# A change to a kernel

A Trainium2 kernel in Tile. Each change is traced through the code before it is run; then its result is given, and at the end why.

## The inputs

From the reference program:

~~~python
D_MODEL = 1024
BATCH = 1
SEQ = 2048
DEPTH = 1
DEC_BATCH = 8
DEC_SEQ = 4
PAST_LEN = 2048
PAGE_SIZE = 128
HEAD_DIM = 64
CONV_W = D_MODEL // 4
ATTN_W = D_MODEL // 2
MEM_W = D_MODEL // 4
ATTN_HEADS = ATTN_W // HEAD_DIM
MEM_HEADS = MEM_W // HEAD_DIM
CONV_GROUPS = CONV_W // HEAD_DIM
D_MIX = CONV_W + ATTN_W + MEM_W
CONV_WIDTH = 3
N_MEM = 256
DILATED_CONFIGS = ((128, 1), (512, 4), (2048, 16))
WINDOW_MAX = 2048
ATTN_BLOCK = 128
ALIBI_MAX = 8.0
RMS_EPS = 1e-6
SPLITS = (CONV_W, CONV_W, CONV_W, ATTN_W, ATTN_W, ATTN_W, MEM_W, D_MIX)
D_IN = sum(SPLITS)
kernel_name = "hymba_conv_dilated_alibi_memxattn_step"
F32 = jnp.float32
_drawn_inputs = setup_inputs
def setup_inputs(seed: int = 0) -> dict:
    key = jax.random.key(seed)
    ks = jax.random.split(key, 20)
    n_buf = min(WINDOW_MAX, PAST_LEN)
    nrm = jax.random.normal
    return {
        "x_prompt": nrm(ks[0], (BATCH, SEQ, D_MODEL), F32),
        "x_sample": nrm(ks[1], (DEC_BATCH, DEC_SEQ, D_MODEL), F32),
        "mem_prompt": nrm(ks[2], (BATCH, N_MEM, D_MODEL), F32),
        "cache_win_k": nrm(ks[3], (DEPTH, DEC_BATCH, n_buf, ATTN_HEADS, HEAD_DIM), F32),
        "cache_win_v": nrm(ks[4], (DEPTH, DEC_BATCH, n_buf, ATTN_HEADS, HEAD_DIM), F32),
        "cache_conv": nrm(ks[5], (DEPTH, DEC_BATCH, CONV_WIDTH - 1, CONV_W), F32),
        "cache_mem_k": nrm(ks[6], (DEPTH, DEC_BATCH, N_MEM, MEM_HEADS, HEAD_DIM), F32),
        "cache_mem_v": nrm(ks[7], (DEPTH, DEC_BATCH, N_MEM, MEM_HEADS, HEAD_DIM), F32),
        "g_in": 1.0 + 0.02 * nrm(ks[8], (DEPTH, D_MODEL), F32),
        "w_in": nrm(ks[9], (DEPTH, D_MODEL, D_IN), F32) * D_MODEL ** -0.5,
        "conv_w": nrm(ks[10], (DEPTH, CONV_WIDTH, CONV_W), F32) * CONV_WIDTH ** -0.5,
        "g_mem": 1.0 + 0.02 * nrm(ks[11], (DEPTH, D_MODEL), F32),
        "w_mem_kv": nrm(ks[12], (DEPTH, D_MODEL, 2 * MEM_W), F32) * D_MODEL ** -0.5,
        "w_out": nrm(ks[13], (DEPTH, D_MIX, D_MODEL), F32) * D_MIX ** -0.5,
        "g_final": 1.0 + 0.02 * nrm(ks[14], (D_MODEL,), F32),
    }
def setup_inputs(seed=0):
    import zlib
    import numpy as np
    out = dict(_drawn_inputs(seed))
    spreads = {}
    factors = {'g_mem': 8.025, 'g_final': 8.259}
    for name, (base, spread) in spreads.items():
        noise = np.random.default_rng([zlib.crc32(name.encode()), seed]).standard_normal(out[name].shape)
        drawn = base * np.exp(spread * noise) if base else spread * noise
        out[name] = __import__('jax').numpy.asarray(drawn.astype(out[name].dtype))
    for name, factor in factors.items():
        out[name] = (out[name] * factor).astype(out[name].dtype)
    return out
~~~

## The kernel

This version passes the check below. Parts that the changes do not touch are left out, as marked.

~~~python
from contextlib import ExitStack, contextmanager, nullcontext
import concourse.bass as bass
import concourse.tile as tile
from concourse import mybir
from concourse.masks import make_identity
from concourse._compat import with_exitstack
F = mybir.dt.float32
R = mybir.dt.float32r
BF = mybir.dt.bfloat16
I32 = mybir.dt.int32
AF = mybir.ActivationFunctionType
OP = mybir.AluOpType
AX = mybir.AxisListType
PSUM = bass.MemoryType.PSUM
DRAM = bass.MemoryType.DRAM
D = 1024
T = 2048
NS = 32
NR = T + NS
H = 8
HM = 4
# ... lines 22 to 27 stand in the diff
def ap_of(x, off, dims):
    return bass.AP(tensor=x.tensor, offset=x.offset + off, ap=dims)
def sample_attention(tc, stack, env):
    nc = tc.nc
    psP, psT, dqs, dmix = (env[k] for k in ("psA", "psQ", "dqs", "dmix"))
    ident, ones, pi, pf = (env[k] for k in ("ident", "ones", "pi", "pf"))
    ck, cv, cmk, cmv, s_k, s_v = (env[k] for k in ("ck", "cv", "cmk", "cmv", "s_k", "s_v"))
    sp = stack.enter_context(tc.tile_pool(name="smp", bufs=1, side="right", reuse_waits="tile"))
    def bits(name, shift, mask):
        t = sp.tile([128, 1], I32, name=name + "_i")
        o = sp.tile([128, 1], F, name=name)
        nc.vector.tensor_scalar(t, pi, shift, mask, op0=OP.arith_shift_right, op1=OP.bitwise_and)
        nc.vector.tensor_copy(o, t)
        return o
    def line(name, n, pattern):
        t = sp.tile([128, n], F, name=name)
        nc.gpsimd.iota(t, pattern=pattern, base=0, channel_multiplier=0, allow_small_or_imprecise_dtypes=True)
        return t
    j4 = line("j4", 4, [[1, 4]])
    dts = sp.tile([128, 4, 4], F, name="dts")
    tm = sp.tile([128, 4], F, name="tm")
    dj = sp.tile([128, 4], F, name="dj")
    nc.vector.tensor_scalar(dj, j4, pf, None, op0=OP.subtract)
    nc.vector.tensor_scalar(tm, dj, 0.0, BIG, op0=OP.is_gt, op1=OP.mult)
    nc.vector.scalar_tensor_tensor(dts[:, 0], dj, 128.0, tm, op0=OP.add, op1=OP.add)
    nc.vector.memset(tm, 0.0)
    nc.vector.tensor_scalar(tm, tm, pf, -4.0, op0=OP.add, op1=OP.mult)
    nc.vector.tensor_scalar(dts[:, 1], tm, 512.0, None, op0=OP.add)
    nc.vector.tensor_scalar(dts[:, 2], tm, 4.0, 2048.0, op0=OP.mult, op1=OP.add)
    ip = bits("ip", 0, 3)
    bp = bits("bp", 2, 31)
    nc.vector.tensor_scalar(dj, j4, ip, None, op0=OP.subtract)
    nc.vector.tensor_scalar(tm, dj, 0.0, BIG, op0=OP.is_lt, op1=OP.mult)
    nc.vector.tensor_add(dts[:, 3], dj, tm)
    mult = sp.tile([128, 4], F, name="mult")
    nc.vector.tensor_scalar(tm, dj, 0.0, None, op0=OP.is_ge)
    nc.vector.tensor_scalar(mult, dj, 0.0, 2.0, op0=OP.is_equal, op1=OP.mult)
    nc.vector.tensor_add(mult, mult, tm)
    bt = sp.tile([128, 4, 4, 8], F, name="bt")
    for h in range(H):
        nc.vector.tensor_scalar(bt[:, :, :, h], dts, -SLOPE[h], None, op0=OP.mult)
    other = line("other", 8, [[1, 8]])
    nc.vector.tensor_scalar(other, other, bp, -BIG, op0=OP.not_equal, op1=OP.mult)
# ... lines 71 to 73 left out
    nc.vector.tensor_scalar(hcol, hcol, hp, None, op0=OP.is_equal)
    sel = line("sel", 16, [[1, 16]])
    nc.vector.tensor_scalar(sel, sel, bjp, None, op0=OP.is_equal)
# ... lines 77 to 84 left out
    turn = [0]
    @contextmanager
    def pool():
        with tc.tile_pool(name="smpx", bufs=1, side="right", reuse_waits="tile") as p:
# ... lines 89 to 100 left out
    def attend(sc, nset, items_of, width, row0, mul):
        Rm = sp.tile([128, 8, 32], F, name="sR")
# ... lines 103 to 105 left out
        pt = psT.tile([128, 4, 128], F, name="qk")
        for hf in range(2):
# ... lines 108 to 110 left out
        pb = psT.tile([128, 4, 128], F, name="qk")
        for hf in range(2):
# ... lines 113 to 124 left out
        pl = psT.tile([128, 4, 128], F, name="qk")
        for hf in range(2):
# ... lines 127 to 130 left out
        for hf in range(2):
            po = psP.tile([128, 1024], F, name="acc")
# ... lines 133 to 145 left out
            pc = psT.tile([128, 4, 128], F, name="qk")
            nch = width // 128
            for cc in range(nch):
                nc.tensor.matmul(pc[:, cc, 0:16], om[:, cc * 128:(cc + 1) * 128], sel, start=(cc == 0), stop=True,
                                 skip_group_check=True)
# ... lines 151 to 235 left out
def tile_step(ctx, tc, x_prompt, x_sample, mem_prompt, ck, cv, cconv, cmk, cmv, g_in, w_in, conv_w,
# ... lines 237 to 239 left out
    cp = ctx.enter_context(tc.tile_pool(name="consts", bufs=1))
    dr = ctx.enter_context(tc.tile_pool(name="scratch", bufs=1, space=DRAM))
    psR = ctx.enter_context(tc.tile_pool(name="psR", bufs=1, space=PSUM))
    class Ring:
        def __init__(self, ids):
            self.ids, self.n = ids, 0
        def tile(self, shape, dtype, name=None):
            self.n += 1
            t = psR.tile([128, 512], dtype, name="b%d" % self.ids[self.n % len(self.ids)])
            if len(shape) == 3:
                return t.rearrange("p (a b) -> p a b", a=shape[1])
            if len(shape) == 4:
                return t.rearrange("p (a b c) -> p a b c", a=shape[1], b=shape[2])
            return t
    psP, psQ, psT = Ring((0, 1)), Ring((2, 3)), Ring((4, 5))
    psA = ctx.enter_context(tc.tile_pool(name="psA", bufs=1, space=PSUM))
# ... lines 256 to 262 left out
    dmix = dr.tile([1024, NR], F, name="dmix")
    dqs = dr.tile([NS, 768], F, name="dqs")
    ident = cp.tile([128, 128], F, name="ident")
# ... lines 266 to 275 left out
    memv = cp.tile([128, 2, HM * 64], F, name="memv")
# ... lines 277 to 291 left out
    def load_w(src, c0, lo_eng):
        hi = wp.tile([128, 8, 128], R, name="whi")
        lo = wp.tile([128, 8, 128], R, name="wlo")
        for a in range(0, 8, 4):
            raw = wp.tile([128, 4, 128], F, name="wraw")
# ... lines 297 to 306 left out
    NA = T // 2 + NS
    GROUPS = [("A", 0, 384), ("A", 384, 384), ("A", 768, 288), ("B", 0, 512), ("B", 512, 512)]
    hT = {}
# ... lines 310 to 324 left out
        for _ in proj_steps(*args):
# ... lines 326 to 352 left out
    hA = ctx.enter_context(tc.tile_pool(name="rowsA", bufs=1))
    hA2 = p0.enter_context(tc.tile_pool(name="rowsA2", bufs=1))
    wp = p0.enter_context(tc.tile_pool(name="weights", bufs=2))
    hT["A"] = [(hA2 if i else hA).tile([128, 2, 8, n], R, name="hA%d" % i) for i, n in enumerate((384, 384, NA - 768))]
    with ExitStack() as p1:
        hB = p1.enter_context(tc.tile_pool(name="rowsB", bufs=1, side="right"))
        hT["B"] = [hB.tile([128, 8, 1024], R, name="hB_" + s) for s in ("hi", "lo")]
        with ExitStack() as pv:
            wv = pv.enter_context(tc.tile_pool(name="wv", bufs=1, side="right"))
            wk = pv.enter_context(tc.tile_pool(name="work1", bufs=2, side="right"))
            def first_rms(xt):
                sq = wk.tile([128, D], BF, name="sq", bufs=1)
                parts = [wk.tile([128, 1], F, name="ss") for _ in range(2)]
                for k in range(2):
                    sl = slice(k * 512, (k + 1) * 512)
# ... lines 368 to 375 left out
            def norm_t(src, n, gt, hs, c0):
# ... lines 377 to 382 left out
                for k in range(2 if src is None else 1):
                    sl = slice(k * 512, (k + 1) * 512) if src is None else slice(0, D)
                    nc.vector.scalar_tensor_tensor(xt[:n, sl], xt[:n, sl], ss[:n], gt[:n, sl], op0=OP.mult, op1=OP.mult)
                hi, lo = hs
                for a in range(0, 8, 4):
                    pt = psT.tile([128, 4, 128], F, name="pt")
# ... lines 389 to 402 left out
            def values(rb, half, c0):
                if rb == 16:
                    c0 = NA - 128
                (hh, hl), p = rows_at(half, c0)
                ps = psP.tile([128, 512], F, name="pp")
                mm3(ps, lambda d: hh[:, d, p:p + 128], lambda d: hl[:, d, p:p + 128], lambda d: wvh[:, d], lambda d: wvl[:, d])
                vt = wk.tile([128, 512], F, name="vt", bufs=1)
                if rb < 16:
                    nc.vector.tensor_copy(vt, ps)
                    nc.sync.dma_start(pv_r[rb], vt)
                else:
                    nc.vector.tensor_copy(vt[96:], ps[96:])
                    nc.sync.dma_start(s_v[0].rearrange("b s h e -> (b s) (h e)"), vt[96:])
            r0 = rows(0)
            for i in range(4):
                raw = f32(wp.tile([128, 8, 128], R, name=("whi", "wlo")[i % 2])).rearrange("p (a b) c -> p a (b c)", a=2)
# ... lines 419 to 424 left out
            def memory():
# ... lines 426 to 430 left out
                for ct in range(4):
# ... lines 432 to 438 left out
                    if ct < 2:
                        mh, ml = mt[:, 256:512], mt[:, 512:768]
# ... lines 441 to 444 left out
                    pt = psT.tile([128, 4, 128], F, name="pt")
# ... lines 446 to 452 left out
                    dst = (p_mk if ct < 2 else p_mv)[0, 0].rearrange("(a p) h e -> p a (h e)", p=128)
# ... lines 454 to 468 left out
        zw = p0.enter_context(tc.tile_pool(name="zw", bufs=2, reuse_waits="tile"))
        kw = p1.enter_context(tc.tile_pool(name="kw", bufs=1, side="right", reuse_waits="tile"))
        def q_out(pr, qraw):
            for q in range(4):
                part = qraw[:, 512 * q:512 * q + 512]
                hi = zw.tile([128, 512], R, name="ehi")
                lo = zw.tile([128, 512], R, name="elo")
# ... lines 476 to 481 left out
            pt = psT.tile([128, 4, 128], F, name="pt")
# ... lines 483 to 507 left out
        def k_out(pr, kraw):
            for q in range(4):
                part = kraw[:, 512 * q:512 * q + 512]
                hi = zw.tile([128, 512], R, name="ehi")
                lo = zw.tile([128, 512], R, name="elo")
# ... lines 513 to 517 left out
                pt = psT.tile([128, 4, 128], F, name="pt")
# ... lines 519 to 524 left out
            pt = psT.tile([128, 4, 128], F, name="pt")
# ... lines 526 to 549 left out
        for c in range(2):
# ... lines 551 to 566 left out
            nc.vector.tensor_scalar(y[:, :T], u[:, :T], w[2], None, op0=OP.mult)
            def tap(k, yo, ui):
                nc.vector.scalar_tensor_tensor(yo, ui, w[k], yo, op0=OP.mult, op1=OP.add)
            tap(1, y[:, 128:T], u[:, :T - 128])
            tap(0, y[:, 256:T], u[:, :T - 256])
# ... lines 572 to 575 left out
            pt = psT.tile([128, 4, 128], F, name="pt")
            nc.tensor.transpose(pt[:, 0, :16], ccs[:, c * 128:(c + 1) * 128], ident[:16, :16])
            nc.vector.tensor_copy(us[:, :, 0:2], pt[:, 0, :16].rearrange("p (b k) -> p b k", k=2))
            nc.vector.tensor_copy(us[:, :, 2:6], u[:, T:].rearrange("p (b k) -> p b k", k=4))
            ys = y[:, T:].rearrange("p (b k) -> p b k", k=4)
            nc.vector.tensor_scalar(ys, us[:, :, 2:6], w[2], None, op0=OP.mult)
# ... lines 582 to 586 left out
            nc.vector.tensor_copy(uc[:, 17:18], u[:, T - 1:T])
            pt = psT.tile([128, 4, 128], F, name="pt")
            nc.tensor.transpose(pt[:18, 0], uc, ident)
            un = kw.tile([18, 128], F, name="un")
            nc.scalar.activation(un, pt[:18, 0], AF.Copy)
            nc.sync.dma_start(s_cv[0].rearrange("b k c -> (b k) c")[:, c * 128:(c + 1) * 128], un[:16])
            nc.sync.dma_start(p_cv[0, 0][:, c * 128:(c + 1) * 128], un[16:18])
            def ev_cb(ps, half, o, n):
                for a, cc, m in split_cols(half, o, n):
                    nc.vector.tensor_mul(y[:, cc:cc + m], y[:, cc:cc + m], ps[:, a:a + m])
                for a, cc, m in split_cols(half, o, n):
                    nc.sync.dma_start(dmix[c * 128:(c + 1) * 128, cc:cc + m], y[:, cc:cc + m])
# ... lines 599 to 604 left out
            return proj_steps(wcol, W0["z"] + ct * 128, lambda ps, half, o, n: ev_z(ps, half, o, n, ct), halves, nc.gpsimd,
                              wz if ct >= 6 else None)
        wz = {}
        for ct in range(8):
            for _ in z_proj(ct, "AB" if ct < 8 - ZL else "B"):
                pass
        env = dict(locals())
        with tc.high_priority(1700):
            sample_attention(tc, p1, env)
    def z_last():
        steps = [z_proj(ct, "A") for ct in range(8 - ZL, 8)]
        for g in range(3):
            for x in steps:
                next(x)
                yield
            if g == 0:
                units[1].load_qk()
    p2 = ctx.enter_context(ExitStack())
    wk = p2.enter_context(tc.tile_pool(name="work2", bufs=2, side="right", reuse_waits="tile"))
# ... lines 624 to 629 stand in the diff
        def tile(self, shape, dtype, name=None):
            if name in ("ks", "qh", "ql"):
                i = ("ks", "qh", "ql").index(name)
                return hT["A"][0].rearrange("p s c n -> p (s c n)")[:, T * i:T * i + T]
# ... lines 634 to 642 stand in the diff
        return qh, ql
    parts_ = [None, None]
    dmax = [dr.tile([64, 32], F, name="dmax%d" % i) for i in range(2)]
    psQ, psT = Ring((2, 3, 4)), Ring((5,))
    class Maxima:
        def __init__(self, turn, Rm, n):
            if parts_[turn] is None:
                parts_[turn] = keys[turn].tile([128, 64, 5], F, name="mparts")
                nc.gpsimd.memset(parts_[turn], -BIG)
            self.parts, self.Rm, self.n, self.d = parts_[turn], Rm, n, dmax[turn]
        def add(self, out, scores):
            nc.vector.tensor_reduce(out, scores, axis=AX.X, op=OP.max, apply_transpose=True)
        def finish(self, half):
            sl = slice(32 * half, 32 * half + 32)
            m = wk.tile([128, 32], F, name="mx")
            nc.vector.tensor_reduce(m, self.parts[:, sl, 0:self.n], axis=AX.X, op=OP.max)
            pt = psT.tile([128, 4, 128], F, name="pt")
            nc.tensor.transpose(pt[:32, 0], m, ident)
            mc = wk.tile([32, 32], F, name="mc")
            nc.vector.tensor_reduce(mc, pt[:32, 0].rearrange("p (q c) -> p c q", q=4), axis=AX.X, op=OP.max)
            nc.sync.dma_start(self.d[sl], mc)
            nc.sync.dma_start(self.Rm[:, 1024 * half:1024 * half + 1024], ap_of(self.d, 1024 * half, [[0, 128], [1, 1024]]))
    class Sums:
        def __init__(self):
            self.ps = psP.tile([128, 4, 128], F, name="pp")
            self.first = [True] * 4
        def add(self, g, c0, n, weights, last=False):
            out = self.ps.rearrange("p a b -> p (a b)")[32 * g:32 * g + 32, c0:c0 + n]
            if weights.ndim == 3:
                out = out.rearrange("p (x y) -> p x y", y=weights.shape[2])
            nc.tensor.matmul(out, ones32, weights, start=self.first[g], stop=last, skip_group_check=True)
            self.first[g] = False
# ... lines 675 to 677 left out
    def finish_head(o_sb, sums, row, at):
        rx = wk.tile([128, 16, 64], F, name="rx", bufs=1)
        ls = rx[:, 0:8].rearrange("p (a b) c -> p a (b c)", a=4)
        with tc.high_priority(700):
            nc.scalar.activation(ls.rearrange("p a (J b) -> p a J b", b=8),
                                 sums.ps.rearrange("p x y -> p (x y)").rearrange("p (J a b) -> p a J b", a=4, b=8), AF.Copy)
        yield at
        pt = psP.tile([128, 4, 128], F, name="pp")
        for a in range(4):
            nc.tensor.transpose(pt[:, a], ls[:, a], ident)
        rl = wk.tile([128, 16], F, name="rl")
        with tc.high_priority(700):
            nc.vector.reciprocal(rl.rearrange("p (a g) -> p a g", g=4), pt[:, :, 0::32])
            mark["spread"] = nc.scalar.activation(rx, rl.unsqueeze(2).to_broadcast([128, 16, 64]), AF.Copy)
        for k in range(2):
            yield at + 0.24 + 0.04 * k
            pb = psP.tile([128, 4, 128], F, name="pp")
            for i in range(4):
                c = 8 * k + 2 * i
                nc.tensor.transpose(pb[:, i], rx[:, c:c + 2].rearrange("p a e -> p (a e)"), ident)
            nc.vector.tensor_mul(o_sb[:, 4 * k:4 * k + 4], o_sb[:, 4 * k:4 * k + 4], pb)
        for g in range(2):
            dst = dmix[row:row + 64, :T].rearrange("p (r g b) -> p g r b", g=2, b=128)[:, g]
            nc.sync.dma_start(dst, o_sb[g * 64:(g + 1) * 64])
    def qk(out, keys, a, b):
        nc.tensor.matmul(out, keys, a, start=True, stop=False)
        nc.tensor.matmul(out, keys, b, start=False, stop=True)
    def biased(S, dt, sl, ps):
        nc.vector.scalar_tensor_tensor(S, dt, sl, ps, op0=OP.mult, op1=OP.add)
    class Head:
        def __init__(self, h, turn):
            self.h, self.turn, self.kr = h, turn, None
        def load_qk(self):
            h, kp = self.h, keys[self.turn]
            self.ks = kp.tile([128, T], R, name="ks")
            nc.sync.dma_start(f32(self.ks[0:64]), dk_hi[h * 64:(h + 1) * 64])
            nc.sync.dma_start(f32(self.ks[64:128]), dk_lo[h * 64:(h + 1) * 64])
            self.q = q_load(h * 64, self.turn)
        def load_v(self):
            vp = vals[self.turn]
            v1 = vp.tile([128, 16, 64], F, name="v1")
            v2 = vp.tile([128, 4, 4, 64], F, name="v2")
            v3 = vp.tile([128, 16, 64], F, name="v3")
            vsrc = p_v[0, 0, :, self.h, :]
            nc.sync.dma_start(v3, vsrc.rearrange("(b r) e -> b r e", r=16))
            for r4 in range(4):
                nc.sync.dma_start(v2[:, r4], vsrc.rearrange("(j k r) e -> r k j e", r=4, k=128)[r4])
            nc.sync.dma_start(v1, vsrc.rearrange("(j k) e -> k j e", k=128))
            self.v = v1, v2, v3
        def regroup(self, d, parts):
            if self.kr is None:
                self.kr = keys[self.turn].tile([128, T], R, name="kr")
# ... lines 730 to 732 left out
        def scores(self):
            sl = -SLOPE[self.h]
            kp, vp = keys[self.turn], vals[self.turn]
            ks, (qh, ql) = self.ks, self.q
            kr = self.kr
            qh4 = qh.rearrange("p (r u) -> p r u", r=4)
            ql4 = ql.rearrange("p (r u) -> p r u", r=4)
            Rm = vp.tile([128, T], F, name="Rm")
            S3 = vp.tile([128, 4, 16, 32], F, name="S3")
            SS = vp.tile([128, 16, 4, 2, 32], F, name="SS")
            self.Rm, self.S1, self.S2, self.S3 = Rm, SS, [], S3
            mx = self.mx = Maxima(self.turn, Rm, 5)
            parts = mx.parts.rearrange("p (r J) s -> p r J s", r=4)
            d3 = dt3.rearrange("p (J b) -> p J b", b=8)
            for rp in range(8):
                r4, a0 = rp // 2, 2 * (rp % 2)
                ps = psQ.tile([128, 2, 256], F, name="qk")
# ... lines 750 to 760 left out
            for jq in range(4):
                S = SS[:, 4 * jq:4 * jq + 4]
                for jp in range(2):
                    ps = psQ.tile([128, 2, 256], F, name="qk").rearrange("p j (r J c) -> p j r J c", r=4, J=2)
# ... lines 765 to 782 left out
            for r4 in range(4):
                S = vp.tile([128, 4, 8, 32], F, name="S", bufs=4)
                self.S2.append(S)
                for jp in range(2):
                    ps = psQ.tile([128, 2, 256], F, name="qk").rearrange("p j (J c) -> p j J c", c=32)
# ... lines 788 to 804 left out
        def values(self):
            S1, S2, S3 = self.S1, self.S2, self.S3
            mr = self.Rm.rearrange("p (r J c) -> p r J c", r=4, c=32)
            v1, v2, v3 = self.v
            po = psA.tile([128, 2, 512], F, name="acc")
            po4 = po.rearrange("p R (J a b) -> p R a J b", a=4, b=8)
            sums = Sums()
# ... lines 812 to 815 left out
            def weights2(r4):
                S = S2[r4]
# ... lines 818 to 829 left out
            self.mx.finish(1)
            weights3(1)
            for r4 in range(2, 4):
                weights2(r4)
            for jq in range(4):
                S = S1[:, 4 * jq:4 * jq + 4]
# ... lines 836 to 838 left out
                nc.gpsimd.tensor_sub(S[:, :, :, 0], S[:, :, :, 0], own)
                nc.gpsimd.tensor_sub(S[:, :n, :, 1], S[:, :n, :, 1], nxt)
                w = nc.scalar.activation(S[:, :n], S[:, :n], AF.Exp)
                if jq == 1:
                    mark["weights"] = w
                if n < 4:
                    nc.scalar.activation(S[:, 3, :, 0], S[:, 3, :, 0], AF.Exp)
            def products2(rh):
                for j in range(4):
                    n = 256 if j < 3 else 128
                    for g in range(2):
                        r4 = 2 * rh + g
                        pv(rh, g, po[:, rh, 128 * j:128 * j + n], v2[:, r4, j], S2[r4][:, j, 0:n // 32].rearrange("p J c -> p (J c)"))
            def products3(rh):
                for a in range(4):
                    for g in range(2):
                        r = 4 * a + 2 * rh + g
                        pv(rh, g, po4[:, rh, a], v3[:, r], S3[:, 2 * rh + g, :, 8 * a:8 * a + 8])
            yield 0.60
            products2(0)
            yield 0.65
            products3(0)
            yield 0.68
            products3(1)
            for g in range(4):
                sums.add(g, 0, 512, S3[:, g].rearrange("p J c -> p (J c)"))
            yield 0.77
            products2(1)
            yield 0.80
            for g in range(4):
                sums.add(g, 0, 512, S2[g][:, :, 0:4].rearrange("p j J c -> p j (J c)"))
            for g in range(4):
                sums.add(g, 128, 384, S2[g][:, 0:3, 4:8].rearrange("p j J c -> p j (J c)"))
            for jq in range(4):
                yield (0.84, 0.91, 0.97, 1.05)[jq]
                for j in range(4 * jq, 4 * jq + 4):
                    m = 2 if j < 15 else 1
                    for rh in range(2):
                        for g in range(2):
                            pv(rh, g, po[:, rh, 32 * j:32 * j + 32 * m], v1[:, j],
                               S1[:, j, 2 * rh + g, 0:m].rearrange("p J c -> p (J c)"), last=(j == 15))
            o_sb = wk.tile([128, 8, 128], F, name="osb", bufs=1)
            o_v = o_sb.rearrange("p (a r) (J b) -> p r a J b", r=2, b=8)
            for rh in range(2):
                nc.scalar.activation(o_v[:, rh], po4[:, rh], AF.Copy)
            yield 1.12
            for g in range(4):
                sums.add(g, 32, 480, S1[:, 0:15, g, 1])
# ... lines 887 to 947 stand in the diff
        while a or b:
            if a and (not b or done >= 0):
                with tc.high_priority(350):
                    a = next(first, "end") != "end"
                done -= n2
            elif b:
                b = next(second, "end") != "end"
                done += n1
    streams = []
    def advance(to):
        while True:
            due = [x for x in streams if x[0] <= to]
            if not due:
                return
            x = min(due, key=lambda y: y[0])
            place = next(x[1], None)
            if place is None:
                streams.remove(x)
            else:
                x[0] = place - x[2]
    def period(scores, n, values):
        streams.append([0.0, values, 0.0])
        for i in range(n):
            advance(i / n)
            with tc.high_priority(350):
                next(scores, None)
        with tc.high_priority(350):
            for _ in scores:
                pass
        advance(1.0)
# ... lines 978 to 991 stand in the diff
        units[n + 1].load_qk()
        for k in range(2):
            yield 0.37 + 0.09 * k
            with behind("spread"):
# ... lines 996 to 1001 stand in the diff
                units[n + 1].regroup(16, (2 * k, 2 * k + 1))
    def periods(first, last, n):
        for i in range(first, last):
            streams.append([0.0, loads(i), 0.0])
# ... lines 1006 to 1038 stand in the diff
    nc.sync.dma_start(gf, ap_of(g_final, 0, [[0, 128], [1, D]]))
    class Rows:
        def __init__(self, rb, banks):
            self.rb, self.banks = rb, banks
            self.n, self.c0 = (128, rb * 128) if rb < 16 else (NS, T)
            self.mx = ow.tile([128, 8, 128], F, name="mx", bufs=2)
            self.zt = ow.tile([128, 8, 128], F, name="zg", bufs=2)
            self.mh = ow.tile([128, 8, 128], R, name="mh")
            self.ml = ow.tile([128, 8, 128], R, name="ml")
            self.xt = ow.tile([128, D], F, name="xo", bufs=3)
            self.ps = [b() for b in banks]
            self.count = 0
        def load(self):
            n, c0 = self.n, self.c0
            nc.sync.dma_start(self.zt[:, :, :n], dz.rearrange("(c p) n -> p c n", p=128)[:, :, c0:c0 + n])
            nc.sync.dma_start(self.xt[:n], xr[self.rb] if self.rb < 16 else xs)
        def part(self, a, b):
            n, c0 = self.n, self.c0
            mx, zt, mh, ml = (t[:, a:b] for t in (self.mx, self.zt, self.mh, self.ml))
            nc.sync.dma_start(mx[:, :, :n], dmix.rearrange("(c p) n -> p c n", p=128)[:, a:b, c0:c0 + n])
            nc.vector.tensor_mul(mx[:, :, :n], mx[:, :, :n], zt[:, :, :n])
            if n < 128:
                nc.vector.memset(mx[:, :, n:], 0.0)
            nc.scalar.activation(mh, mx, AF.Copy)
            nc.vector.tensor_sub(ml, mx, f32(mh))
        def products(self, chunks):
            for k in range(2):
                sl = slice(k * 512, (k + 1) * 512)
                for d in chunks:
                    first, last = d == CH[0], d == CH[-1]
                    for i, (l, r) in enumerate(((self.mh, woh), (self.ml, woh), (self.mh, wol))):
                        nc.tensor.matmul(self.ps[k], l[:, d], r[d][:, sl], start=first and i == 0, stop=last and i == 2)
                    yield
        def products_and_finish(self):
            xt, parts = self.xt, []
            for k in range(2):
                sl = slice(k * 512, (k + 1) * 512)
                for d in CH:
                    for i, (l, r) in enumerate(((self.mh, woh), (self.ml, woh), (self.mh, wol))):
                        nc.tensor.matmul(self.ps[k], l[:, d], r[d][:, sl], start=d == CH[0] and i == 0,
                                         stop=d == CH[-1] and i == 2)
                nc.vector.tensor_add(xt[:, sl], xt[:, sl], self.ps[k])
                sq = ow.tile([128, D], BF, name="sq", bufs=1)
                ss = ow.tile([128, 1], F, name="ss")
                nc.scalar.activation(sq[:, sl], xt[:, sl], AF.Square, accum_out=ss)
                parts.append(ss)
            ss = parts[1]
            nc.vector.tensor_add(ss, ss, parts[0])
            nc.vector.tensor_scalar(ss, ss, 1.0 / D, EPS, op0=OP.mult, op1=OP.add)
            nc.gpsimd.tensor_tensor(ss, ss, nhalf, op=OP.pow)
            for k in range(2):
                sl = slice(k * 512, (k + 1) * 512)
                nc.vector.scalar_tensor_tensor(xt[:, sl], xt[:, sl], ss, gf[:, sl], op0=OP.mult, op1=OP.mult)
                nc.sync.dma_start(yr[self.rb][:, sl], xt[:, sl])
        def finish(self):
            n, xt = self.n, self.xt
            for k in range(2):
                sl = slice(k * 512, (k + 1) * 512)
                nc.vector.tensor_add(xt[:n, sl], xt[:n, sl], self.ps[k][:n])
            ss = rms(xt, n, ow)
            nc.vector.scalar_tensor_tensor(xt[:n], xt[:n], ss[:n], gf[:n], op0=OP.mult, op1=OP.mult)
            nc.sync.dma_start(yr[self.rb] if self.rb < 16 else y_s.rearrange("b s d -> (b s) d"), xt[:n])
    def wide(ring):
        return lambda: ring.tile([128, 512], F)
    bq, bt_, bp = wide(Ring((2, 3))), wide(Ring((4, 5))), wide(Ring((0, 1)))
    early = []
    def all_of(r):
        r.load()
        r.part(0, 8)
        yield from r.products(CH)
        r.finish()
    def first_rows():
        yield from all_of(Rows(16, [bq, bq]))
        for rb, b in ((0, bt_), (1, bq)):
            r = Rows(rb, [b, b])
            early.append(r)
# ... lines 1115 to 1121 stand in the diff
        for _ in r.products(CH[7:]):
            pass
        r.finish()
    for rb in range(2, 15):
        for _ in all_of(Rows(rb, [bp, bp])):
            pass
    r = Rows(15, [bp, bp])
    r.load()
    r.part(0, 8)
    r.products_and_finish()
_INS = ['x_prompt', 'x_sample', 'mem_prompt', 'cache_win_k', 'cache_win_v', 'cache_conv', 'cache_mem_k', 'cache_mem_v',
        'g_in', 'w_in', 'conv_w', 'g_mem', 'w_mem_kv', 'w_out', 'g_final']
_OUTS = [(1, 2048, 1024), (8, 4, 1024), (1, 1, 2048, 8, 64), (1, 1, 2048, 8, 64), (1, 1, 2, 256), (1, 1, 256, 4, 64),
         (1, 1, 256, 4, 64), (1, 8, 4, 8, 64), (1, 8, 4, 8, 64), (1, 8, 2, 256)]
def kernel(**inputs):
    import numpy as _np
    import concourse.bacc as _bacc
    import concourse.tile as _tile
    from concourse import mybir as _mybir
    from concourse.bass_utils import run_bass_kernel_spmd as _run
    nc = _bacc.Bacc("TRN2", target_bir_lowering=False, num_devices=1)
    arrays, args = {}, []
    for name in _INS:
        a = _np.ascontiguousarray(inputs[name])
        arrays[f"in_{name}_dram"] = a
        args.append(nc.dram_tensor(f"in_{name}_dram", a.shape, _mybir.dt.from_np(a.dtype), kind="ExternalInput").ap())
    for i, shape in enumerate(_OUTS):
        args.append(nc.dram_tensor(f"out_{i}_dram", shape, F, kind="ExternalOutput").ap())
# ... lines 1150 to 1153 left out
~~~

## The check

Each version is built for the chip and then run in the instruction-level simulator with its race detector on. The run must end, and the outputs must be finite and agree with the reference within bounds. A version can fail by a data race, a semaphore race, a deadlock, NaN or inf, wrong values, a read of memory that it has not written, or a refusal by the build. The simulator fills memory that was never written with NaN and refuses most reads of bytes that still belong to an earlier tile. Tile gives a tile its slot at its first write; tiles of one tag take their slots in the order in which the code first writes them, while other ready work may be reordered; a deadlock over slots is found when the kernel is built.

## Change 1, to the kernel above

~~~diff
--- before.py
+++ after.py
@@ -22,6 +22,7 @@
 BIG = 1.0e30
 ZL = 2
 EPS = 1e-6
+EARLY = (0, 1, 2)
 SLOPE = [2.0 ** -(h + 1) for h in range(H)]
 def f32(ap):
     return ap.bitcast(F)
@@ -624,6 +625,7 @@
     vals, keys = [None, None], [None, None]
     p2v = ctx.enter_context(ExitStack())
     p2q = ctx.enter_context(ExitStack())
+    p2k = ctx.enter_context(ExitStack())
     vals[0] = p2v.enter_context(tc.tile_pool(name="vals0", bufs=1, side="right", reuse_waits="tile"))
     keys[0] = p2q.enter_context(tc.tile_pool(name="keys0", bufs=1, side="right", reuse_waits="tile"))
     class Keys1:
@@ -634,9 +636,9 @@
             return self.pool.tile(shape, dtype, name=name)
     keys[1] = Keys1()
     d1 = dt1.rearrange("p (r J c) -> p r J c", r=4, J=2)
-    def q_load(row, turn):
-        qh = keys[turn].tile([128, T], R, name="qh")
-        ql = keys[turn].tile([128, T], R, name="ql")
+    def q_load(row, turn, hi="qh", lo="ql"):
+        qh = keys[turn].tile([128, T], R, name=hi)
+        ql = keys[turn].tile([128, T], R, name=lo)
         for g in range(2):
             nc.sync.dma_start(f32(qh[g * 64:(g + 1) * 64]), dq_hi[row:row + 64])
             nc.sync.dma_start(f32(ql[g * 64:(g + 1) * 64]), dq_lo[row:row + 64])
@@ -887,61 +889,75 @@
             for g in range(4):
                 sums.add(g, 0, 512, S1[:, :, g, 0], last=True)
             yield from finish_head(o_sb, sums, 256 + self.h * 64, 1.21)
+    psM, psMQ = Ring((4, 5)), Ring((2, 3))
     class MemHead:
-        def __init__(self, h, turn):
-            self.h, self.turn = h, turn
+        def __init__(self, h):
+            self.h = h
         def load_qk(self):
-            h = self.h
-            self.q = q_load(512 + h * 64, self.turn)
-            self.mk = mk = keys[self.turn].tile([128, T], R, name="ks").rearrange("p (a b) -> p a b", b=128)[:, 0:2]
+            h, k = self.h, self.h % 2
+            self.q = q_load(512 + h * 64, 0, *(("ks", "kr") if k else ("qh", "ql")))
+            self.mk = mk = keys[0].tile([128, 2, 128], R, name="mk%d" % k)
             nc.sync.dma_start(f32(mk[0:64]).rearrange("p a b -> p (a b)"), dmk_hi[h * 64:(h + 1) * 64])
             nc.sync.dma_start(f32(mk[64:128]).rearrange("p a b -> p (a b)"), dmk_lo[h * 64:(h + 1) * 64])
-        def load_v(self):
-            pass
+            self.P = {}
         def regroup(self, d, parts):
             pass
-        def scores(self):
-            vp, mk, (qh, ql) = vals[self.turn], self.mk, self.q
-            Rm = vp.tile([128, T], F, name="Rm")
-            mx = Maxima(self.turn, Rm, 2)
-            S = {}
-            for hf in range(2):
-                for kb in range(2):
-                    S[kb, hf] = vp.tile([128, 8, 128], F, name="S", bufs=4)
-                for q in range(2):
-                    for kb in range(2):
-                        ps = psQ.tile([128, 4, 128], F, name="qk")
-                        c = 1024 * hf + 512 * q
-                        qk(ps, mk[:, kb], qh[:, c:c + 512], ql[:, c:c + 512])
-                        nc.scalar.activation(S[kb, hf][:, 4 * q:4 * q + 4], ps, AF.Copy)
-                    yield
-                for kb in range(2):
-                    mx.add(mx.parts[:, 32 * hf:32 * hf + 32, kb], S[kb, hf].rearrange("p r (x c) -> p (r x) c", c=32))
-            self.S, self.Rm = S, Rm.rearrange("p (r b) -> p r b", b=128)
-            for hf in range(2):
-                mx.finish(hf)
-                yield
-        def values(self):
-            h, S, Rm = self.h, self.S, self.Rm
-            po = psA.tile([128, 2, 512], F, name="acc")
-            sums = Sums()
-            o_sb = wk.tile([128, 8, 128], F, name="osb", bufs=1)
-            o_v = o_sb.rearrange("p (a r) (J b) -> p r a J b", r=2, b=8)
-            for hf in range(2):
-                for kb in range(2):
-                    nc.gpsimd.tensor_sub(S[kb, hf], S[kb, hf], Rm[:, 8 * hf:8 * hf + 8])
-                    nc.scalar.activation(S[kb, hf], S[kb, hf], AF.Exp)
-                yield 0.25 + 0.4 * hf
-                for kb in range(2):
-                    for g in range(2):
-                        nc.tensor.matmul(po[g * 64:(g + 1) * 64, hf], memv[:, kb, h * 64:(h + 1) * 64],
-                                         S[kb, hf][:, 4 * g:4 * g + 4].rearrange("p x y -> p (x y)"),
-                                         start=(kb == 0), stop=(kb == 1), skip_group_check=True)
-                nc.scalar.activation(o_v[:, hf], po[:, hf].rearrange("p (J a b) -> p a J b", a=4, b=8), AF.Copy)
+        def weights(self, G):
+            qh, ql = self.q
+            mk = self.mk.rearrange("p a b -> p (a b)")
+            P = self.P[G] = vals[0].tile([128, 4, 8, 32], F, name="S", bufs=4).rearrange("p t a b -> p t (a b)")
+            m, l = wk.tile([128, 4], F, name="mm"), wk.tile([128, 4], F, name="ml")
+            for i in range(2):
+                ps = psMQ.tile([128, 2, 256], F, name="qk")
+                for k in range(2):
+                    c = 512 * G + 256 * i + 128 * k
+                    nc.tensor.matmul(ps[:, k], qh[:, c:c + 128], mk, start=True, stop=False)
+                    nc.tensor.matmul(ps[:, k], ql[:, c:c + 128], mk, start=False, stop=True)
+                nc.vector.tensor_reduce(m[:, 2 * i:2 * i + 2], ps, axis=AX.X, op=OP.max)
+                nc.vector.tensor_scalar(m[:, 2 * i:2 * i + 2], m[:, 2 * i:2 * i + 2], -1.0, None, op0=OP.mult)
+                for k in range(2):
+                    t = 2 * i + k
+                    nc.scalar.activation(P[:, t], ps[:, k], AF.Exp, bias=m[:, t:t + 1], accum_out=l[:, t:t + 1])
+            nc.vector.reciprocal(l, l)
+            if G % 2:
+                for t in range(4):
+                    nc.vector.tensor_scalar(P[:, t], P[:, t], l[:, t:t + 1], None, op0=OP.mult)
+            else:
+                nc.gpsimd.tensor_mul(P, P, l.unsqueeze(2).to_broadcast([128, 4, 256]))
+        def turn(self, G):
+            if G == 0:
+                self.PT = vals[0].tile([128, 4, 16, 32], F, name="S3").rearrange("p g a b -> p g (a b)")
+            elif G == 2:
+                self.PT = vals[0].tile([128, T], F, name="Rm").rearrange("p (g b) -> p g b", g=4)
             for kb in range(2):
-                for r4 in range(4):
-                    sums.add(r4, 0, 512, S[kb, r4 // 2][:, 4 * (r4 % 2):4 * (r4 % 2) + 4].rearrange("p x y -> p (x y)"), last=kb == 1)
-            yield from finish_head(o_sb, sums, 768 + h * 64, 1.2)
+                pt = psM.tile([128, 4, 128], F, name="pt")
+                for t in range(4):
+                    nc.tensor.transpose(pt[:, t], self.P[G][:, t, 128 * kb:128 * kb + 128], ident)
+                out = self.PT[:, 2 * (G % 2) + kb].rearrange("p (a b) -> p a b", b=128)
+                if kb:
+                    nc.vector.tensor_copy(out, pt)
+                else:
+                    nc.scalar.activation(out, pt, AF.Copy)
+        def values(self, hf):
+            h = self.h
+            if hf == 0:
+                if h % 2:
+                    self.o_sb = vals[0].tile([128, 4, 4, 64], F, name="v2").rearrange("p (x a) c b -> p (x a c b)", x=2)
+                else:
+                    self.o_sb = vals[0].tile([128, 16, 64], F, name="v1").rearrange("p a b -> p (a b)")
+                self.o_sb = self.o_sb.rearrange("p (r b) -> p r b", b=128)
+            po = psM.tile([128, 512], F, name="pt")
+            for kb in range(2):
+                for g in range(2):
+                    nc.tensor.matmul(po[g * 64:(g + 1) * 64], memv[:, kb, h * 64:(h + 1) * 64], self.PT[:, 2 * g + kb],
+                                     start=(kb == 0), stop=(kb == 1), skip_group_check=True)
+            o_v = self.o_sb.rearrange("p (a r) (J b) -> p r a J b", r=2, b=8)
+            nc.scalar.activation(o_v[:, hf], po.rearrange("p (J a b) -> p a J b", a=4, b=8), AF.Copy)
+            if hf:
+                row = 768 + h * 64
+                for g in range(2):
+                    dst = dmix[row:row + 64, :T].rearrange("p (r g b) -> p g r b", g=2, b=128)[:, g]
+                    nc.sync.dma_start(dst, self.o_sb[g * 64:(g + 1) * 64])
     def interleave(first, second, n1, n2):
         a = b = True
         done = 0
@@ -978,14 +994,14 @@
         for x in streams:
             x[0] -= 1.0
             x[2] += 1.0
-    units = [Head(h, h % 2) for h in range(H)] + [MemHead(h, h % 2) for h in range(HM)]
+    units = [Head(h, h % 2) for h in range(H)] + [MemHead(h) for h in range(HM)]
     units[0].load_qk()
     units[0].load_v()
     units[0].regroup(16, range(4))
     interleave(units[0].scores(), z_last(), 24, 3 * ZL)
     p0.close()
     vals[1] = ctx.enter_context(tc.tile_pool(name="vals1", bufs=1, reuse_waits="tile"))
-    keys[1].pool = p2q.enter_context(tc.tile_pool(name="keys1", bufs=1, reuse_waits="tile"))
+    keys[1].pool = p2k.enter_context(tc.tile_pool(name="keys1", bufs=1, reuse_waits="tile"))
     units[1].regroup(16, range(4))
     def loads(n):
         yield 0.2
@@ -996,6 +1012,10 @@
                 units[n].regroup(4, (2 * k, 2 * k + 1))
             if k == 0:
                 units[n].load_v()
+        if n == H - 1:
+            yield 0.6
+            units[H + 1].load_qk()
+            return
         for k in range(2):
             yield 0.72 + 0.14 * k
             with behind("weights"):
@@ -1006,33 +1026,46 @@
             period(units[i].scores(), n, units[i - 1].values())
     with tc.manual_schedule(engines={mybir.EngineType.PE, mybir.EngineType.SP}):
         periods(1, H, 24)
-    periods(H, len(units) - 1, 6)
-    advance(9.0)
-    with tc.high_priority(350):
-        for _ in units[-1].scores():
-            pass
+        p2k.close()
+        CH = range(8)
+        woh, wol = {}, {}
+        room = [hT["A"][0].rearrange("p s c n -> p (s c n)")[:, D * i:D * i + D] for i in range(6)]
+        def load_wo(pool, chunks):
+            for d in chunks:
+                for x in (woh, wol):
+                    x[d] = room.pop() if room else pool.tile([128, D], R, name="wo%d" % (2 * d + (x is wol)))
+            for d in chunks:
+                for k in range(2):
+                    raw = pool.tile([128, 512], F, name="woraw", bufs=2)
+                    sl = slice(k * 512, (k + 1) * 512)
+                    nc.sync.dma_start(raw, w_out[0][d * 128:(d + 1) * 128, sl])
+                    nc.scalar.activation(woh[d][:, sl], raw, AF.Copy)
+                    (nc.gpsimd if (2 * d + k) % 4 < 1 else nc.vector).tensor_sub(wol[d][:, sl], raw, f32(woh[d][:, sl]))
+                    yield
+        wo1 = ctx.enter_context(tc.tile_pool(name="wo1", bufs=1, reuse_waits="tile"))
+        lw = load_wo(wo1, EARLY)
+        streams.append([0.0, units[H - 1].values(), 0.0])
+        mem = units[H:]
+        for n in range(4 * HM + 3):
+            advance(0.09 * n)
+            if n < 4 * HM:
+                mem[n // 4].weights(n % 4)
+            if n in (4, 8):
+                mem[n // 4 + 1].load_qk()
+            if n >= 5:
+                next(lw, None)
+            if 2 <= n < 4 * HM + 2:
+                mem[(n - 2) // 4].turn((n - 2) % 4)
+            if n >= 4 and n % 2 == 0:
+                mem[(n - 4) // 4].values((n - 4) // 2 % 2)
+        advance(9.0)
     p2q.close()
     wo = ctx.enter_context(tc.tile_pool(name="wo", bufs=1, reuse_waits="tile"))
-    CH = range(8)
-    woh, wol = {}, {}
-    room = [hT["A"][0].rearrange("p s c n -> p (s c n)")[:, D * i:D * i + D] for i in range(6)]
-    for d in reversed(CH):
-        woh[d] = room.pop() if d < 3 else wo.tile([128, D], R, name="woh%d" % d)
-        wol[d] = room.pop() if d < 3 else wo.tile([128, D], R, name="wol%d" % d)
-    def load_wo():
-        for d in CH:
-            for k in range(2):
-                raw = wo.tile([128, 512], F, name="woraw", bufs=4)
-                sl = slice(k * 512, (k + 1) * 512)
-                nc.sync.dma_start(raw, w_out[0][d * 128:(d + 1) * 128, sl])
-                nc.scalar.activation(woh[d][:, sl], raw, AF.Copy)
-                (nc.gpsimd if (2 * d + k) % 4 < 1 else nc.vector).tensor_sub(wol[d][:, sl], raw, f32(woh[d][:, sl]))
-                yield
     with tc.high_priority(100):
-        lw = load_wo()
-        for _ in range(8):
-            next(lw)
-    interleave(units[-2].values(), lw, 6, 16)
+        for _ in lw:
+            pass
+        for _ in load_wo(wo, [d for d in CH if d not in EARLY]):
+            pass
     p2v.close()
     ow = ctx.enter_context(tc.tile_pool(name="ow", bufs=2, side="right", reuse_waits="tile"))
     gf = ow.tile([128, D], F, name="gf", bufs=1)
@@ -1115,7 +1148,8 @@
             r.load()
             r.part(0, 7)
             yield from r.products(CH[:7])
-    interleave(units[-1].values(), first_rows(), 6, 80)
+    for _ in first_rows():
+        pass
     for r in early:
         r.part(CH[-1], CH[-1] + 1)
     for r in early:
~~~

### Trace

1. The diff, in order.
   - `EARLY = (0, 1, 2)` is a new constant.
   - `p2k` is a new stack that will hold the pool `keys1`.
   - `q_load` takes the tags of its two tiles as arguments.
   - `MemHead` is rewritten. It adds rings `psM` (banks b4, b5) and `psMQ` (b2, b3), tags `mk0`/`mk1` in `keys[0]`, and `mm`/`ml` in `wk`. It reuses the `vals[0]` tags `S`, `S3`, `Rm`, `v1` and `v2`.
   - `units` builds memory heads without a turn, and `loads` gets a branch for `n == H - 1`.
   - The two trailing `periods`/`interleave` phases become a loop of `4 * HM + 3` = 19 trips inside the manual schedule. That loop also carries the `w_out` load through `wo1`.
   - The tail drains the loader and runs `first_rows()` alone.

2. `q_load` and key loads. In period 7, `loads(7)` calls `units[8].load_qk()` after 0.2, with tags `qh`/`ql` in `keys[0]`. It then calls `units[9].load_qk()` after 0.6, with `ks`/`kr`. The previous owner is head 6, whose scores ended with period 6, so those tags have no later reader. In the loop, n = 4 loads `mem[2]` into `qh`/`ql`; `mem[0].weights` last ran at n = 3. n = 8 loads `mem[3]` into `ks`/`kr`; `mem[1].weights` last ran at n = 7. `mk%d` follows the same parity. Closed by the order of `weights` before `load_qk`.

3. `weights(G)`. The stationary operand is `qh[:, c:c + 128]`, with the high half of q on both partition halves. The moving operand is `mk` flattened to [128, 256], with high on 0..63 and low on 64..127. The two matmuls therefore sum to the full q·k. For G = 3, i = 1, k = 1, c = 1536 + 256 + 128 = 1920, and the slice ends at 2048. Both groups share one 2 KiB bank: k = 0 is finished before k = 1's `start=True` clears bits. The Trainium skill's PSUM page says only bits are cleared, not data, so `ps[:, 0]` survives.

4. Softmax. `m` is the row maximum, negated, and is used as an SBUF bias of `activation`; `l` gets the sum by `accum_out`. The row lies along the free axis (256 memory slots), so the reduction is the whole softmax denominator. GpSimd's `tensor_mul(P, P, ...)` touches only SBUF. Operands are legal.

5. `S` slots, bufs=4. The allocation at n = 4 takes the slot of n = 0, whose last reader is `turn(0)` at n = 2. The last reader of slot n is always trip n + 2, before n + 4. Head 6's `S2` tiles are last read after 0.80 of period 7. No slot cycle arises here.

6. PSUM rings. Every `psMQ` and `psM` tile is written and read inside one call. Head 7's `finish` on b5 and its `psP` tiles on b0/b1 are consumed in code order too. Head 6's tail at 1.05 reads `v1` near 0.05 of the loop's clock, before `mem[0].values(0)` writes the `v1` tag at n = 4 (0.36).

7. `turn` and `values`: which `PT` does each `values` call see? `turn(0)` does `self.PT = vals[0].tile([128, 4, 16, 32], F, name="S3")`, and `turn(2)` does `self.PT = vals[0].tile([128, T], F, name="Rm")`. A single attribute is rebound. Trips by hand:
   - n = 2: `mem[0].turn(0)`, PT = S3, blocks 0 and 1 written.
   - n = 3: `mem[0].turn(1)`, blocks 2 and 3 of S3 written.
   - n = 4: `mem[(4-2)//4].turn(2)` is `mem[0].turn(2)`. It rebinds PT to the Rm tile and writes `self.PT[:, 2 * (G % 2) + kb]`, which is blocks 0 and 1.
   - Still n = 4: `if n >= 4 and n % 2 == 0` calls `mem[0].values(0)`, after `turn` in the loop body.

8. Does `values(0)` perhaps keep the old binding? It reads `self.PT[:, 2 * g + kb]` for g = 0, 1 and kb = 0, 1, so blocks 0 to 3 of the current PT, the Rm tile. Nothing saved the S3 tile under another name. Blocks 2 and 3 of this Rm tile are first written by `turn(3)` at n = 5. No line writes them earlier under this tile; the slot's previous contents are head 6's `Rm`. The matmul with g = 1 thus reads bytes that this tile never wrote and that belong to an earlier tile. Since the tile already got its slot by the writes of blocks 0 and 1, the read has an address, and no producer exists for it to wait on.

9. Middle and last trips. n = 6: `mem[1].turn(0)` concerns another object, and `mem[0].values(1)` reads its Rm tile after n = 5 filled it, which is right. n = 8 repeats the fault for `mem[1]`, and n = 16 for `mem[3]` with `turn(2)`. Even were the stale read tolerated, blocks 0 and 1 would be the weights of queries 1024.. used for queries 0.., so values would be wrong as well.

10. `wo1`: the six `room` pieces of D = 1024 fill 2·8·384 = 6144 elements of `hT["A"][0]`. EARLY uses exactly six, so `wo1` holds only two `woraw` slots of 2 KiB. It replaces `keys1` with its `kr` of 8 KiB and `mparts`. The last `Keys1` readers in that tile are head 7's scores, and the loader starts at n = 5. Three chunks give six yields, fewer than the 14 calls, so the loader ends. Later `wo` takes ten tiles of 4 KiB and 4 KiB of raw, against 40 + 8 before; with `wo1` still open the sum is equal.

11. Right-side growth is `mk0` + `mk1` = 2 KiB plus small statistics. The total cannot be formed from the printed lines. `p2k.close()` frees the left pool before `wo1` opens; `keys0` is on the right, so the closing order holds.

12. Output path: `o_v[:, hf]` and `po` both view as [128, 4, 16, 8], and `dmix` rows 768 + 64h match the old ones. The `v1`/`v2` reuse alternates by head parity: mem[0] stores at n = 6, mem[2] writes at n = 12.

13. Weighing. No build refusal or slot cycle was found in printed lines. The certain fault, on every schedule, is `mem[0].values(0)` at n = 4 reading the just-rebound Rm tile, half of it unwritten. The simulator is forecast to refuse that read of bytes still holding head 6's data, before any wrong values are compared.

Verdict before the run: it reads memory that it has not written, or goes out of bounds (chance of passing: 3 in 100).

### Result

The version read memory that it had not written, or went out of bounds.

~~~text
RuntimeError: Attempt to read data for sbuf tensor Rm_9737 (id: 963) accessed memory that's potentially conflicting with
  - Rm_8698 (line 742, id: 898)
~~~

## Trying a fix

Step 8 found this fault: `Rm_9737` is the tile that `turn(2)` binds at n = 4, and `Rm_8698 (line 742, id: 898)` is head 6's `Rm`, whose bytes blocks 2 and 3 still hold. `values` must run before that rebinding.

~~~diff
--- before.py
+++ after.py
@@ -1055,8 +1055,8 @@
             if n >= 5:
                 next(lw, None)
+            if n >= 4 and n % 2 == 0:
+                mem[(n - 4) // 4].values((n - 4) // 2 % 2)
             if 2 <= n < 4 * HM + 2:
                 mem[(n - 2) // 4].turn((n - 2) % 4)
-            if n >= 4 and n % 2 == 0:
-                mem[(n - 4) // 4].values((n - 4) // 2 % 2)
         advance(9.0)
     p2q.close()
~~~

At n = 4, `values(0)` now reads the `S3` tile filled at n = 2 and 3, and at n = 6 `values(1)` reads `Rm`, filled at n = 4 and 5. All four heads follow this pattern, and no space is added. The remaining risk is hidden: head 7's `finish(1)` reads `mparts` after `p2k.close()`, though the `woraw` loads follow its DMAs on SP, and the left-out lines may hide another fault. Chance of passing: 85 in 100.

The patched version passed the check.

The pass confirms that the order within a trip was the fault; it was not run on a chip. The patch cures it, keeping the change whole. "`values` must run before that rebinding" is too strong: a saved handle to the `S3` tile would also do. Given up: the transposes of `turn` no longer stand between the previous trip's copies and the matmuls of `values`. The `mparts` read after `p2k.close()` raised no complaint.

## Why change 1 failed

The check's rule decides the case: most reads of bytes that still belong to an earlier tile are refused, and the read by this matmul is one of them. Before the change, `S[kb, hf]` held every half under its own key and `scores` filled them all before `values` ran, so no handle was rebound ahead of its reader.

By the code a chip would be harmed too (not run): half 0 would multiply `memv` by weights of queries from 1024 and by stale bytes, giving wrong rows in `dmix`.

The trace in hindsight. Steps 7 and 8 decided it, by running the trips n = 2, 3 and 4 by hand. The message bears out the tag that they named and the refusal that step 13 forecast.

The recounts agree: 19 trips, six `room` pieces from 6144 elements, 14 loader calls against six yields, repeats at n = 8 and 16. Trip n = 12 repeats the fault too, for `mem[2]`, which step 9 leaves out.

The wrong weights named in step 9 share the same cause and are absent from the patched version. The space total that step 11 left open, because it rested on lines not printed, is settled: the failing version got past the build, and the patched version passed.

To carry over. When a software-pipelined rewrite keeps a tile handle in one attribute, run the trips by hand and check whether a later call rebinds it before the reader of the earlier tile has been issued.
